# A change to a kernel

A Trainium2 kernel in raw Bass. Each change is traced through the code before it is run; then its result is given, and at the end why.

## The inputs

From the reference program:

~~~python
D_MODEL = 1024
BATCH = 1
SEQ = 512
DEPTH = 2
PLE_DIM = 256
HEAD_DIM = 64
N_Q_HEADS = 16
N_KV_HEADS = 4
Q_PER_KV = N_Q_HEADS // N_KV_HEADS
WINDOW = 128
BLOCK = 128
ROPE_THETA = 10000.0
ATT_Q = N_Q_HEADS * HEAD_DIM
ATT_KV = N_KV_HEADS * HEAD_DIM
RW_HEADS = 16
RW_HEAD = 64
RW_DIM = RW_HEADS * RW_HEAD
DECAY_RANK = 64
ICLR_RANK = 64
GATE_RANK = 160
RW_SHIFT_COLS = 3 * RW_DIM + DECAY_RANK + ICLR_RANK + GATE_RANK
D_IN = ATT_Q + 2 * ATT_KV + RW_SHIFT_COLS + 2 * D_MODEL
FFN_DIM = 2816
CONV_W = 3
NORM_EPS = 1e-6
GN_EPS = 64e-5
POOL_WINDOWS = (2, 4, 8, 16)
N_POOL_GROUPS = len(POOL_WINDOWS)
POOL_GROUP_DIM = D_MODEL // 8
POOL_DIM = N_POOL_GROUPS * POOL_GROUP_DIM
N_HEADS = D_MODEL // 128
QK_NOPE = 64
QK_ROPE = 32
V_DIM = 64
Q_LORA = 384
KV_LORA = 256
ATTN_DIM = N_HEADS * V_DIM
Q_BLOCK = 128
D_FF = 4 * D_MODEL
N_MOD = 6
EPS = 1e-6
IN_SPLITS = (POOL_DIM, Q_LORA, KV_LORA, QK_ROPE, D_MODEL, D_MODEL)
D_IN_2 = sum(IN_SPLITS)
def setup_inputs(seed=0):
    out = dict(first_inputs(seed))
    for name, value in second_inputs(seed + 1).items():
        if name != "x":
            out[name + "_2"] = value
    return out
def setup_inputs(seed=0):
    import zlib
    import numpy as np
    out = dict(_drawn_inputs(seed))
    spreads = {}
    factors = {'att_sinks': 4.512,
     'rw_gn_b': 5.179,
     'conv_b': 4.865,
     'ln1_g_2': 8.0,
     'ln2_g_2': 8.0,
     'b_ada_2': 6.409,
     'q_norm_g_2': 8.0,
     'w_uq_2': 5.505,
     'kv_norm_g_2': 8.0,
     'w_uk_2': 6.332,
     'pool_scale_2': 8.0,
     'final_g_2': 2.828}
    for name, (base, spread) in spreads.items():
        noise = np.random.default_rng([zlib.crc32(name.encode()), seed]).standard_normal(out[name].shape)
        drawn = base * np.exp(spread * noise) if base else spread * noise
        out[name] = __import__('jax').numpy.asarray(drawn.astype(out[name].dtype))
    for name, factor in factors.items():
        out[name] = (out[name] * factor).astype(out[name].dtype)
    return out
~~~

## The kernel

This version passes the check below. Parts that the changes do not touch are left out, as marked.

~~~python
from contextlib import ExitStack
import numpy as np
import concourse.bass as bass
from concourse import mybir
# ... lines 5 to 14 stand in the diff
D = 1024
KD = D // P
LAYERS = 2
UNIT = 1024
RAW = 2
SLOTS = 3
LEAD = 2
PART = 8
GRING = 12
# ... lines 24 to 28 left out
HEADS, KV, HD = 16, 4, 64
PAIRS = 8
FFN = 2816
FT = FFN // P
# ... lines 33 to 36 left out
CB = 64
NEG = -1e30
# ... lines 39 to 44 left out
PAR1 = {}
# ... lines 46 to 49 left out
    PAR1[_name] = _at
# ... lines 51 to 66 left out
class Steps:
    def __init__(self, *names, first=None):
        self.at = {n: i + 1 for i, n in enumerate(names)}
        self.first = {n: i + 1 for i, n in enumerate(first or names)}
        self.n = len(names)
        assert set(self.first) == set(self.at)
    def __call__(self, turn, name):
        return turn * self.n + self.at[name] if turn else self.first[name]
def semaphores(ctx, nc, names):
    made = [ctx.enter_context(nc.semaphore(n)) for n in names]
# ... lines 77 to 127 left out
        last = column_sums(pe, b, b["sq"][:, i % 2], False, i == KD - 1)
# ... lines 129 to 134 left out
        last = pe.transpose(b["rstd"][:, c * P:(c + 1) * P], rt[:, c:c + 1].broadcast_to([P, P]), b["c"]("ident"))
# ... lines 136 to 147 left out
def split_matmuls(pe, ps, left, right, n, start=True, stop=True):
    last = None
# ... lines 150 to 156 left out
def columns_of(unit, n, at=0, width=P, j=0, m=P):
    def part(x):
# ... lines 159 to 174 left out
class HighParts:
    def __init__(self, s, b, freed):
        self.s, self.b, self.freed, self.u = s, b, freed, LEAD
    def upto(self, act, n):
        while self.u < min(n, len(self.freed) + self.b["leads"]):
# ... lines 180 to 183 left out
            act.activation(self.b["Whi"][:, weight_slot(self.b, u)], self.b["raw"][:, raw_slot(self.b, u)], ACT.Copy).then_inc(self.s["w_hi"], 1)
# ... lines 185 to 187 left out
def low_parts(pool, s, b, first, end, pieces=1):
    for u in range(max(first, LEAD), end):
        pool.wait_ge(s["w_hi"], u - LEAD + 1)
        slot = weight_slot(b, u)
        for i in range(pieces):
            part = slice(i * UNIT // pieces, (i + 1) * UNIT // pieces)
            last = pool.tensor_tensor(b["Wlo"][:, slot, part], b["raw"][:, raw_slot(b, u), part], b["Whi"][:, slot, part].bitcast(F32), SUB)
        last.then_inc(s["w_lo"], 1)
# ... lines 196 to 235 left out
def split_act(act, s, name, b, high, n, shift=None, extra=None):
    for i in range(n):
# ... lines 238 to 240 left out
        if shift:
            act.activation(high[:, i], b["t2"][:, i % 2], ACT.Identity, bias=shift(i)).then_inc(s[name + "_hi"], 1)
        else:
            act.activation(high[:, i], b["t2"][:, i % 2], ACT.Copy).then_inc(s[name + "_hi"], 1)
# ... lines 245 to 304 left out
PREP_V = Steps("c0", "c1", "c2", "c3", "cm", "fe", "cx", "kkr", "big", "rn", "kk", "b", "na", "nr", "kf", "ks", "rk",
# ... lines 306 to 324 left out
POST_V = Steps("bv", "d", "rr", "rw", "yn", "ya", "o", "og", "yh", "yl")
# ... lines 326 to 361 left out
    banks, before, last = {}, {}, {}
# ... lines 363 to 376 left out
        last[bank] = key
# ... lines 378 to 404 left out
def half(h):
    return slice(64 * h, 64 * h + 64)
# ... lines 407 to 410 left out
def rwkv_gemm_pe(pe, s, b, ring, p, x, part=0, parts=1):
# ... lines 412 to 417 left out
    last = split_matmuls(pe, rwkv_bank(b, "g", p, x), (lambda k: high(at + k), lambda k: low(at + k)),
                         tiles_of(b["hh"][:, at:at + n], b["hl"][:, at:at + n]), n, start=part == 0, stop=part == parts - 1)
    if part == parts - 1:
        last.then_inc(s["gemm_p"], 1)
def early_query_pe(pe, s, b, ring, i, part=0, parts=1):
# ... lines 423 to 428 left out
    last = split_matmuls(pe, rwkv_bank(b, "q", i), (lambda k: high(at + k), lambda k: low(at + k)),
                         tiles_of(b["hh"][:, at:at + n], b["hl"][:, at:at + n]), n, start=part == 0, stop=part == parts - 1)
# ... lines 431 to 440 left out
        ps = claim(pe, s, b, "g", p, y)
        split_matmuls(pe, ps, columns_of(w, n, at=j * P), tiles_of(b["loh"][:, first:3], b["lol"][:, first:3]), n) \
# ... lines 443 to 451 left out
        last = pe.transpose(ps[:, c * P:(c + 1) * P], wide[:, c * P:(c + 1) * P], b["c"]("ident"))
# ... lines 453 to 458 left out
    ps = claim(pe, s, b, "ssq", p)
# ... lines 460 to 462 left out
    ps = claim(pe, s, b, "rn", p)
# ... lines 464 to 482 left out
    ps = b["ps"][:, TR_BANK[x]]
    for c in range(BLK):
        blk = src[:, c] if x == "trA" else src[:, c * P:(c + 1) * P]
        last = pe.transpose(ps[:, c * P:(c + 1) * P], blk, b["c"]("ident"))
# ... lines 487 to 510 left out
    ps = b["ps"][:, BANK_GV]
# ... lines 512 to 543 left out
def rwkv_tail_pe(pe, s, b, ring, p):
# ... lines 545 to 572 left out
    ps = b["ps"][:, BANK_M]
# ... lines 574 to 578 left out
    ps = b["ps"][:, BANK_N]
    for c in range(3):
# ... lines 581 to 583 left out
        for h in range(2):
            last = pe.matmul(into[h], b["Kt"][:, c, half(h)], b["Vt"][:, c, vhalf(h)], start=False, stop=True,
                             skip_group_check=True)
    last.then_inc(s["tail_p"], 1)
    for h in range(2):
        for c in range(BLK):
            pe.matmul(b["ps"][:, BANK_RY + h, c * P:(c + 1) * P], b["Wm"][:, h, c], b["TB"][:, h, c, 1], start=c == 0, stop=False,
                      skip_group_check=True)
# ... lines 592 to 608 left out
    ps = claim(pe, s, b, "t", p, "Y")
    pe.wait_ge(s["tail_v"], TAIL_V(p, "S3"))
    for c in (1, 2, 3):
        last = pe.matmul(ps[:, c * P:(c + 1) * P], b["N"][:, c - 1], b["RY"][:, c * P:(c + 1) * P], start=True, stop=True)
# ... lines 613 to 616 left out
    ps = claim(pe, s, b, "post", p, x)
    if x == "bonus":
        pe.wait_ge(s["prep_v"], PREP_V(p, "rk"))
        last = pe.matmul(ps, b["c"]("bdswap"), b["rk"][:, p % 2], start=True, stop=True)
    elif x == "mean":
        pe.wait_ge(s["tail_v"], TAIL_V(p, "Y"))
        last = pe.matmul(ps, b["c"]("bd"), b["y"][:], start=True, stop=True)
    elif x == "var":
        pe.wait_ge(s["post_a"], POST_A(p, "sq"))
        last = head_sums(pe, ps, b["ysq"], b)
    else:
        pe.wait_ge(s["post_v"], POST_V(p, "rw"))
        last = head_spread(pe, ps, b["ysq"], b)
    last.then_inc(s["post_p"], 1)
def unit1(p, x):
    return 3 + 4 * p + ("rkLv" if p else "krLv").index(x)
def rwkv_ev_act(act, s, b, p, names):
    for x in names:
# ... lines 635 to 639 left out
        elif x in "wa":
            dst, bias = {"w": (b["wS"], "w0"), "a": (b["aS"], "a0")}[x]
# ... lines 642 to 659 left out
    for dst, src, k in ((b["en"], b["cm"], DECAY), (b["cm"], b["cm"], -DECAY), (b["cum"], b["cum"], -DECAY)):
# ... lines 661 to 665 left out
def rwkv_front_act(act, s, b, p, x):
    act.wait_ge(s["front_p"], FRONT_P(p, x))
    ps = b["ps"][:, TR_BANK[x]]
# ... lines 669 to 671 left out
    else:
        dst = {"trB": b["Bt"], "trK": b["Kt"], "trV": b["Vt"]}[x]
# ... lines 674 to 695 left out
    for x, dst, bank, u in (("U", wm, BANK_U, 0), ("Z", b["Zs"], BANK_Z, 1), ("L", wm, BANK_U, 1)):
# ... lines 697 to 701 left out
        ps = b["ps"][:, BANK_N].rearrange("k (c v) -> k c v", v=P)
# ... lines 703 to 724 left out
def rwkv_mix_dve(dve, s, b, p, names="rkv"):
    dst = {"r": b["r"][:], "k": b["k"][:], "v": b["v"][:, p % 2]}
# ... lines 727 to 749 left out
def rwkv_prep1_dve(dve, s, b, p):
    done = lambda x: dve.wait_ge(s["prep_v"], PREP_V(p, x))
# ... lines 752 to 765 left out
def rwkv_rn_dve(dve, s, b, p):
    done = lambda x: dve.wait_ge(s["prep_v"], PREP_V(p, x))
# ... lines 768 to 771 left out
def rwkv_prep2_dve(dve, s, b, p):
    done = lambda x: dve.wait_ge(s["prep_v"], PREP_V(p, x))
# ... lines 774 to 798 left out
def rwkv_prep3_dve(dve, s, b, p):
    done = lambda x: dve.wait_ge(s["prep_v"], PREP_V(p, x))
# ... lines 801 to 810 left out
def rwkv_front_dve(dve, s, b, p):
    mask = b["c"]("tmask").rearrange("j (x t) -> j x t", x=1).broadcast_to([P, 2, 256])
    for i in range(8):
        m, cc, h = i // 4, i // 2 % 2, i % 2
        dve.wait_ge(s["front_p"], FRONT_P(p, f"T{i}"))
        dst = (b["TB"], b["TK"])[m][:, h, 2 * cc:2 * cc + 2].rearrange("j c a t -> j c (a t)")
        dve.tensor_tensor(dst, b["ps"][:, T_BANK[i]].rearrange("j (c x) -> j c x", c=2), mask, MUL) \
# ... lines 818 to 831 left out
def rwkv_inv_dve(dve, s, b, p, between):
    ident = b["c"]("identc").rearrange("j (x t) -> j x t", x=1).broadcast_to([P, BLK, CB])
# ... lines 834 to 847 left out
                dve.tensor_tensor(b["X"][:, h], b["X"][:, h], b["ps"][:, 4 + h, 0:BLK * CB], ADD).then_inc(s["inv_v"], 1)
# ... lines 849 to 851 left out
def rwkv_tail_dve(dve, s, b, p):
# ... lines 853 to 857 left out
    ps = b["ps"][:, BANK_M]
    for c in (1, 2):
        for h in range(2):
            cols = slice(c * P + 64 * h, c * P + 64 * h + 64)
            dve.scalar_tensor_tensor(out=b["M"][half(h), c - 1, half(h)], in0=b["c"]("ident")[half(h), half(h)],
                                     scalar=b["f"][half(h), q, c:c + 1], in1=ps[half(h), cols], op0=MUL, op1=ADD) \
# ... lines 864 to 866 left out
        ps = b["ps"][:, BANK_RY + h]
# ... lines 868 to 891 left out
def rwkv_out_dve(dve, s, b, p):
    done = lambda x: dve.wait_ge(s["post_v"], POST_V(p, x))
    dve.wait_ge(s["post_p"], POST_P(p, "rr"))
    done("d")
    ps = rwkv_bank(b, "post", p, "rr")
# ... lines 897 to 901 left out
def rwkv_out2_dve(dve, s, b, p):
    done = lambda x: dve.wait_ge(s["post_v"], POST_V(p, x))
    done("o")
    ps = rwkv_bank(b, "post", p, "rr")
# ... lines 906 to 912 left out
def rwkv_store_act(act, s, b, p):
    act.wait_ge(s["post_v"], POST_V(p, "yl"))
    act.dma_start(b["park_yh"][p], b["yh"][:].bitcast(F32)).then_inc(s["y_out"], 16)
    act.dma_start(b["park_yl"][p], b["yl"][:].bitcast(F32)).then_inc(s["y_out"], 16)
def rwkv_pe(pe, s, b, ring):
# ... lines 918 to 920 left out
    split_product(pe, claim(pe, s, b, "lo", 2), w, b).then_inc(s["lo_mm"], 1)
# ... lines 922 to 926 left out
    for part in range(1, 4):
# ... lines 928 to 971 left out
def rwkv_act(act, s, b, high):
    def low_rank(i):
        act.wait_ge(s["lo_mm"], i + 1)
        act.activation(b["zp"][:, i, 1:TOK + 1], b["ps"][:, i], ACT.Copy).then_inc(s["lo_z"], 1)
    def bent(i, rows, func):
        act.wait_ge(s["lo_mix"], i + 1)
        act.activation(b["lo"][rows, i], b["lo"][rows, i], func).then_inc(s["lo_act"], 1)
    def low_high(i):
        act.wait_ge(s["lo_act"], i + 1)
        act.activation(b["loh"][:, i], b["lo"][:, i], ACT.Copy).then_inc(s["lo_hi"], 1)
# ... lines 982 to 1044 left out
def rwkv_dve(dve, s, b):
    def mixed(i):
        dve.wait_ge(s["lo_z"], i + 1)
        dve.tensor_tensor(b["dz"][:, i], b["zp"][:, i, 0:TOK], b["zp"][:, i, 1:TOK + 1], SUB).then_inc(s["lo_d"], 1)
        dve.wait_ge(s["lo_d"], i + 1)
        dve.scalar_tensor_tensor(out=b["lo"][:, i], in0=b["dz"][:, i], scalar=b["p"]("mu", i),
                                 in1=b["zp"][:, i, 1:TOK + 1], op0=MUL, op1=ADD).then_inc(s["lo_mix"], 1)
    def low(i):
        dve.wait_ge(s["lo_hi"], i + 1)
        dve.tensor_tensor(b["lol"][:, i], b["lo"][:, i], b["loh"][:, i].bitcast(F32), SUB).then_inc(s["lo_lo"], 1)
# ... lines 1055 to 1126 left out
def rwkv_buffers(ctx, nc, b):
    def sb(name, *shape, dt=F32):
        b[name] = ctx.enter_context(nc.sbuf_tensor(name, [P, *shape], dt))
# ... lines 1130 to 1134 left out
    with ExitStack() as low:
        b["qz"] = low.enter_context(nc.sbuf_tensor("qz", [P, QEARLY, TOK], F32))
# ... lines 1137 to 1147 left out
    sb("AG", BLK, 2, P)
    sb("TB", 2, BLK, 2, P)
    sb("TK", 2, BLK, 2, P)
    sb("Wm", 2, BLK, P)
    sb("M", 2, P)
    sb("N", 3, P)
    sb("rtc", 2 * BLK)
    sb("sdc", 2 * BLK)
    b["ysq"], b["dd"] = b["yl"][:].bitcast(F32), b["y"][:]
# ... lines 1157 to 1166 stand in the diff
    h = tiles_of(b["hh"], b["hl"])
    def turned(i):
        pe.wait_ge(s["q_z"], i + 1)
        if i >= 2:
            pe.wait_ge(s["rope_v"], ROPE_V(i - 2, "t2"))
        pe.matmul(b["ps"][:, 4 + i % 2], b["c"]("perm1"), unturned(b, i), start=True, stop=True).then_inc(s["perm_p"], 1)
    for i in range(QEARLY, 10):
        w = ring.take(pe)
        if i == 8:
            pe.wait_ge(s["q_z"], QEARLY)
        if i == 9:
            pe.wait_ge(s["post_v"], POST_V(PAIRS - 1, "yl"))
        split_matmuls(pe, b["ps"][:, i % 4], columns_of(w, KD), h, KD).then_inc(s["qkv_p"], 1)
        turned(2 * (i - QEARLY))
        turned(2 * (i - QEARLY) + 1)
    pe.wait_ge(s["q_z"], 10)
    for u in range(2):
        if u == 1:
            turned(8)
            turned(9)
        w = ring.take(pe)
        for t in range(BLK):
            left = [lambda k, x=x: x[:, 4 * u + k, t * P:(t + 1) * P] for x in (b["hh"], b["hl"])]
            split_matmuls(pe, b["ps"][:, t, 0:256], left, columns_of(w, 4, width=256, m=256), 4, start=u == 0, stop=u == 1) \
# ... lines 1191 to 1227 stand in the diff
                    kv = 2 * (m // 4) + h
                    last = pe.matmul(b["ps"][half(h), 6 + m % 2, n * P:(n + 1) * P],
# ... lines 1230 to 1235 stand in the diff
        act.wait_ge(s["qkv_p"], i + 1)
        if i >= QEARLY + 2:
            act.wait_ge(s["perm_p"], i - 1)
            act.wait_ge(s["rope_v"], ROPE_V(i - 2, "t1"))
        if i == QEARLY:
            act.wait_ge(s["y_out"], 32 * PAIRS)
        act.activation(b["zr"][:, i % 2], b["ps"][:, i % 4], ACT.Copy).then_inc(s["q_z"], 1)
    for u in (45, 46):
        high.around(act, u)
    table_act(act, b, "exp", ACT.Exp)
# ... lines 1246 to 1280 stand in the diff
def attention_dve(dve, s, b):
    for i in range(10):
        dve.wait_ge(s["q_z"], i + 1)
        if i >= 2:
            dve.wait_ge(s["rope_v"], ROPE_V(i - 2, "q"))
        dve.tensor_tensor(b["t1"][:, i % 2], unturned(b, i), b["cos"][:], MUL).then_inc(s["rope_v"], 1)
        dve.wait_ge(s["perm_p"], i + 1)
# ... lines 1288 to 1334 stand in the diff
def gated_pe(pe, s, b, ring, sources):
    for t in range(4):
        for i, (src, ready) in enumerate(sources):
            if t == 0 and ready:
                pe.wait_ge(*ready)
            for j in range(2):
                w = ring.take(pe)
                if t:
                    pe.wait_ge(*((s["gate_a"], 4 * (t - 1) + 2 * i + j + 1) if i < 2 else
                                 (s["gate_v"], MIX_V(t - 1, "ab"[i - 2] + str(j)))))
                split_matmuls(pe, b["ps"][:, 2 * i + j], columns_of(w, KD), src, KD).then_inc(s["gate_p"], 1)
def mixed_high_act(act, s, b, first, end):
    act.wait_ge(s["gate_p"], 8 * 3 + 4)
    for i in range(first, end):
        act.wait_ge(s["gate_v"], MIX_V(i // 2, f"m{i % 2}"))
        act.activation(b["hh"][:, i], b["mixed"][:, i], ACT.Copy).then_inc(s["mx_hi"], 1)
def mixed_low_dve(dve, s, b, first, end):
    for i in range(first, end):
        dve.wait_ge(s["mx_hi"], i + 1)
        dve.tensor_tensor(b["hl"][:, i], b["mixed"][:, i], b["hh"][:, i].bitcast(F32), SUB).then_inc(s["mx_lo"], 1)
# ... lines 1355 to 1387 left out
        last = split_matmuls(pe, ps, columns_of(w, 1, at=k * P), tiles_of(b["hh"][:, k:k + 1], b["hl"][:, k:k + 1]), 1,
                             start=k == 0, stop=k == KD - 1)
    return last
def split_pair(pe, ready, banks, units, b, done):
    for k in range(KD):
        pe.wait_ge(ready, k + 1)
        for ps, w in zip(banks, units):
            last = split_matmuls(pe, ps, columns_of(w, 1, at=k * P), tiles_of(b["hh"][:, k:k + 1], b["hl"][:, k:k + 1]), 1,
                                 start=k == 0, stop=k == KD - 1)
            if k == KD - 1:
                last.then_inc(done, 1)
def project_pe(pe, s, b, ring, done, copied, ready, name, later=None):
    for m in range(KD):
# ... lines 1401 to 1403 left out
        elif m >= 2:
# ... lines 1405 to 1409 left out
            split_product(pe, b["ps"][:, m % 4], w, b).then_inc(done, 1)
    summed_squares_pe(pe, s, b, name)
def copy_act(act, b, mm, copied, dst, high, first, after, n=8, func=ACT.Copy):
    for m in range(n):
        high.around(act, first + m)
        act.wait_ge(mm, m + 1)
        act.activation(dst[:, m], b["ps"][:, m % 4], func).then_inc(copied, 1)
# ... lines 1417 to 1425 left out
def scale_dve(dve, s, b, done, src, dst, gain, n=KD):
    for i in range(n):
        scaled(dve, b, src, gain)(i, dst[:, i]).then_inc(done, 1)
UP_A = Steps("ca", "cb")
UP_V = Steps("a1", "a2", "b1", "b2")
def ffn_order(tiles, part_units):
    order, at = [], []
    u = 0
    def add(key, n=1):
# ... lines 1435 to 1443 left out
        for q, part in enumerate(parts):
# ... lines 1445 to 1466 left out
    split_matmuls(pe, b["ps"][:, down_bank(i, tiles)], columns_of(w, n), right, n).then_inc(s["dn_p"], 1)
# ... lines 1468 to 1508 left out
            last = split_matmuls(pe, b["ps"][:, down_bank(i, tiles)], left, right, end - first, start=first == 0, stop=end == n)
            if end == n:
                last.then_inc(s["dn_p"], 1)
def ffn_act(act, s, b, high, first):
# ... lines 1513 to 1515 left out
    def g_high(i):
# ... lines 1517 to 1519 left out
        act.activation(b["gh"][:, i % GRING], b["ps"][:, 2 * (i % 2)], ACT.Copy).then_inc(s["g_hi"], 1)
    for key in FFN1[0]:
        high.around(act, first + FFN1[1][key])
        if key[0] == "up":
# ... lines 1524 to 1530 left out
            act.activation(b["acc"][:, slot], b["ps"][:, slot], ACT.Identity, scale=b["p"]("cw2", j * FT + i),
                           bias=b["p"]("cb", j * FT + i)).then_inc(s["up_a"], 1)
# ... lines 1533 to 1546 left out
    ps = b["ps"][:, down_bank(i, FT)]
# ... lines 1548 to 1551 left out
def ffn_dve(dve, s, b):
# ... lines 1553 to 1557 left out
    def g_low(i):
        dve.wait_ge(s["g_hi"], i + 1)
        dve.tensor_tensor(b["gl"][:, i % GRING], b["ps"][:, 2 * (i % 2)], b["gh"][:, i % GRING].bitcast(F32), SUB).then_inc(s["g_lo"], 1)
    for at, key in enumerate(FFN1[0]):
        if at == MODS + SUM_LAG + 1:
            dve.wait_ge(s["m_p"], MODS)
            dve.tensor_copy(b["mods"][:, b["layer"]], b["ps"][:, b["norm_bank"], 0:MODS]).then_inc(s["mods_v"], 1)
# ... lines 1565 to 1600 left out
AT_ATT = 3 + 4 * PAIRS
AT_GATE = AT_ATT + 12
AT_WO = AT_GATE + 32
AT_FFN = AT_WO + KD
AT_E = AT_FFN + FFN1[2]
AT_PG = AT_E + 2
UNITS1 = AT_PG + KD
def enter_layer(b, layer, units, next_units):
    b["layer"], b["units"], b["next_units"] = layer, units, next_units
# ... lines 1610 to 1613 left out
def first_block(nc, b, stream, stream_after, ple, ada, positions):
    names = ["tb2" + x for x in TABLE_SEMS] + ["tab_out", "n1_sp"] + \
        [f"ada_in{i}" for i in range(ADA)] + ["md_v", "m_p", "mods_v"] + [f"w_in{i}" for i in range(RAW)] + ["w_hi", "w_lo", "ple_in", "zeroed", "x_out", "x_back"] + \
        norms("n2", "n3", "n4", "n5", "nx") + [n + x for n in ("h1", "h2") for x in SPLIT_SEMS] + \
        ["res1", "res2", "res3"] + RWKV_SEMS + ATT_SEMS + ["gate_p", "gate_a", "gate_v", "mx_hi", "mx_lo", "wo_p", "wo_z"] + \
        ["up_p", "up_a", "up_v", "up_ge", "up_g", "g_hi", "g_lo", "dn_p", "dn_v", "p_hi", "p_lo", "e_p", "e_z",
         "h3_hi", "h3_lo", "pg_p", "pg_z", "pg_v"]
    with ExitStack() as ctx:
        s, every = semaphores(ctx, nc, names)
        def sb(into, name, *shape, dt=F32):
            b[name] = into.enter_context(nc.sbuf_tensor(name, [P, *shape], dt))
        sb(ctx, "hh", KD, TOK, dt=F32R)
        sb(ctx, "hl", KD, TOK, dt=F32R)
        b["p"] = lambda name, i: b["par"][:, b["layer"], PAR1[name] + i:PAR1[name] + i + 1]
        with ExitStack() as c:
            rwkv_buffers(c, nc, b)
        with ExitStack() as c:
            for name, *shape in (("t1", 2, TOK), ("t2", 2, TOK), ("sq", 2, TOK), ("sacc", TOK)):
                sb(c, name, *shape)
            with ExitStack() as c2:
                for name in ("aoh", "aol"):
# ... lines 1635 to 1642 stand in the diff
                    sb(c3, "mixed", KD, TOK)
                    sb(c3, "sg", 4, TOK)
                    sb(c3, "tab_tb2", 4, TOK)
            with ExitStack() as c2:
                sb(c2, "yT", KD, TOK)
                with ExitStack() as c3:
                    for name in ("gh", "gl"):
                        sb(c3, name, GRING, TOK, dt=F32R)
                    for name, *shape in (("acc", 4, TOK), ("ada", ADA, UNIT), ("macc", 2, ADA_W)):
                        sb(c3, name, *shape)
                with ExitStack() as c3:
                    sb(c3, "pT", 2, TOK)
                    sb(c3, "ph", 2, TOK, dt=F32R)
                    sb(c3, "pl", 2, TOK, dt=F32R)
                    sb(c3, "eT", KD, TOK)
# ... lines 1658 to 1660 left out
        for layer in range(LAYERS):
            enter_layer(b, layer, stream[layer], stream[layer + 1] if layer + 1 < LAYERS else stream_after[0])
            with nc.Block() as block:
                @block.sync
                def _(sp):
                    sp.dma_start(b["park_x"], b["xT"][:]).then_inc(s["x_out"], 16)
                    stream_loads(sp, s, b, LEAD, AT_ATT + 8)
# ... lines 1668 to 1670 left out
                    stream_loads(sp, s, b, AT_ATT + 8, AT_GATE + 2)
                    sp.wait_ge(s["ao_lo"], PAIRS)
                    sp.dma_start(b["tab_tb2"][:, 1].bitcast(I32), positions.broadcast_to([P, TOK])).then_inc(s["tb2_pos"], 16)
                    stream_loads(sp, s, b, AT_GATE + 2, AT_FFN)
                    def beside(u):
# ... lines 1676 to 1680 left out
                        if 0 <= m < MODS:
                            ada_load(sp, s, b, ada, layer, m)
                    stream_loads(sp, s, b, AT_FFN, AT_E + 2, beside)
                    sp.wait_ge(*ffn_done)
                    sp.dma_start(b["pT"][:], ple[layer]).then_inc(s["ple_in"], 16)
                    stream_loads(sp, s, b, AT_E + 2, UNITS1 + b["leads"])
                    sp.wait_ge(s["tab_out"], 32)
                @block.gpsimd
                def _(pool):
                    low_parts(pool, s, b, 0, 3)
                    pool.wait_ge(s["h1_lo"], KD)
                    for t in (b["zp"][:, :, 0:1], b["M"][:], b["N"][:], b["fe"][:]):
# ... lines 1693 to 1699 stand in the diff
                    for i in range(KD):
                        if i == 4:
                            low_parts(pool, s, b, AT_PG + 1, AT_PG + 2)
                        pool.wait_ge(s["h3_hi"], i + 1)
                        pool.tensor_tensor(b["hl"][:, i], b["xT"][:, i], b["hh"][:, i].bitcast(F32), SUB).then_inc(s["h3_lo"], 1)
                    low_parts(pool, s, b, AT_PG + 2, UNITS1 + b["leads"])
                @block.tensor
                def _(pe):
                    ring = Ring(s, b)
# ... lines 1709 to 1713 left out
                    gated_pe(pe, s, b, ring, ((h, None), (h, None), (tiles_of(b["aoh"], b["aol"]), (s["ao_lo"], PAIRS)),
                                              (tiles_of(b["yrh"], b["yrl"]), (s["y_back"], 32 * PAIRS))))
# ... lines 1716 to 1728 left out
                        split_matmuls(pe, b["ps"][:, m % 4], columns_of(w, 2, width=512, j=m % 4 * P), tiles_of(b["ph"], b["pl"]), 2) \
# ... lines 1730 to 1736 left out
                def _(act):
# ... lines 1738 to 1764 left out
                    act.activation(b["ph"][:], b["pT"][:], ACT.Copy).then_inc(s["p_hi"], 1)
                    for m in range(KD):
                        high.around(act, AT_E + m // 4)
                        act.wait_ge(s["e_p"], m + 1)
                        act.activation(b["eT"][:, m], b["ps"][:, m % 4], ACT.Copy).then_inc(s["e_z"], 1)
                        act.wait_ge(s["res2"], 2 * m + 2)
                        act.activation(b["hh"][:, m], b["xT"][:, m], ACT.Copy).then_inc(s["h3_hi"], 1)
# ... lines 1772 to 1814 left out
SOFT2_V = Steps(*[f"a{n}" for n in range(4)], *[f"x{n}" for n in range(4)], "ng")
NORM2_V = Steps("rd", "p0", "p1", "p2", "p3")
# ... lines 1817 to 1823 left out
KOFF = [0, 1, 3, 6]
# ... lines 1825 to 1839 left out
def second_pe(pe, s, b):
# ... lines 1841 to 1865 left out
    def turned(i):
        pe.wait_ge(s["uq_z"], i + 1)
        pe.wait_ge(s["z_z"], 9 if i else 8)
        pe.matmul(b["ps"][:, 2 + i], b["c"]("perm2"), b["zr2"][:, i], start=True, stop=True).then_inc(s["perm_p"], 1)
# ... lines 1870 to 1886 left out
    def scores(h):
        for n in range(BLK):
            if h:
                pe.wait_ge(s["soft_v"], SOFT2_V(h - 1, f"a{n}"))
            pe.matmul(b["ps"][:, n, 0:(n + 1) * P], b["qh"][0:QK, h, n * P:(n + 1) * P], b["kh2"][0:QK, h, 0:(n + 1) * P],
                      start=True, stop=True).then_inc(s["score_p"], 1)
    w = ring.take(pe)
    right = [x[:, 0:1024].rearrange("p (k n) -> p k n", k=KVT) for x in w]
    for t in range(BLK):
        pe.wait_ge(*((s["uq_z"], copied(8 + t)) if t < 2 else (s["uv_z"], t - 1)))
        left = [lambda k, x=x: x[:, k, t * P:(t + 1) * P] for x in (b["ckh"], b["ckl"])]
        split_matmuls(pe, b["ps"][:, 4 + t % 2], left, tiles_of(*right), KVT).then_inc(s["uv_p"], 1)
        if t == 1:
            pe.wait_ge(s["rope_v"], Q_V(1, "q3"))
# ... lines 1901 to 1904 left out
    for h in range(H2):
        if h + 2 < H2:
            scores(h + 2)
        for n in range(BLK):
            pe.wait_ge(s["pn_v"], NORM2_V(h, f"p{n}"))
            if n >= 2 or h:
                pe.wait_ge(s["pt_a"], 4 * h + n - 1)
# ... lines 1912 to 1914 left out
            last.then_inc(s["tr_p"], 1)
        if h % 2 == 0 and h >= 4:
            pe.wait_ge(s["ao_lo"], h // 2 - 1)
        for n in range(BLK):
            pe.wait_ge(s["pt_a"], 4 * h + n + 1)
# ... lines 1920 to 1922 left out
        last.then_inc(s["pv_p"], 1)
# ... lines 1924 to 1955 left out
                    split_matmuls(pe, b["ps"][:, 4 + g], columns_of(w, 1, at=g * P), tiles_of(b["poolh"][:, g:g + 1], b["pooll"][:, g:g + 1]), 1) \
# ... lines 1957 to 1969 left out
def second_act(act, s, b, freed):
# ... lines 1971 to 1973 left out
    def z_copy(i):
# ... lines 1975 to 1978 left out
        else:
            dst = b["cq"][:, i] if i < 3 else b["ckv"][:, i - 3] if i < 5 else b["u"][:, i - 6, 16:16 + TOK]
# ... lines 1981 to 2001 left out
    for i in range(10):
        high.around(act, Q_UNIT[i])
        act.wait_ge(s["q_p"], i + 1)
        ps = b["ps"][:, Q_BANK[i]]
        if i < 2:
            act.activation(b["zr2"][:, i], ps, ACT.Copy).then_inc(s["uq_z"], 1)
        else:
            dst, h = (b["qh"], 2 * (i - 2)) if i < 6 else (b["kh2"], 2 * (i - 6))
# ... lines 2010 to 2016 left out
    def exps(h):
        act.wait_ge(s["soft_v"], SOFT2_V(h, "ng"))
        if h >= 2:
            act.wait_ge(s["pn_v"], NORM2_V(h - 2, "rd"))
        for n in range(BLK):
            cols = slice(KOFF[n] * P, (KOFF[n] + n + 1) * P)
            act.activation(b["sm2"][:, h % 3, cols], b["sm2"][:, h % 3, cols], ACT.Exp, scale=SCALE2, bias=b["ng2"][:, h % 2, n:n + 1],
                           accum_out=b["sum2"][:, h % 2, n:n + 1]).then_inc(s["soft_a"], 1)
    def out_high(j):
        act.wait_ge(s["pv_p"], 2 * j + 2)
        act.activation(b["aoh"][:, j], b["ps"][:, 6 + j % 2], ACT.Copy).then_inc(s["ao_hi"], 1)
# ... lines 2028 to 2081 left out
def second_dve(dve, s, b):
# ... lines 2083 to 2114 left out
    def soft(h):
        q = h % 2
        if h >= 3:
            dve.wait_ge(s["tr_p"], 4 * (h - 2))
        for n in range(BLK):
            cols = slice(KOFF[n] * P, (KOFF[n] + n + 1) * P)
            dve.wait_ge(s["score_p"], 4 * h + n + 1)
            dve.tensor_tensor(b["sm2"][:, h % 3, cols], b["ps"][:, n, 0:(n + 1) * P], b["c"]("cmask")[:, (3 - n) * P:TOK], ADD) \
                .then_inc(s["soft_v"], 1)
        for n in range(BLK):
            cols = slice(KOFF[n] * P, (KOFF[n] + n + 1) * P)
            dve.wait_ge(s["soft_v"], SOFT2_V(h, f"a{n}"))
            dve.tensor_reduce(b["ng2"][:, q, n:n + 1], b["sm2"][:, h % 3, cols], AX.X, MAX).then_inc(s["soft_v"], 1)
        dve.wait_ge(s["soft_v"], SOFT2_V(h, "x3"))
        dve.tensor_scalar(b["ng2"][:, q], b["ng2"][:, q], -SCALE2, None, MUL).then_inc(s["soft_v"], 1)
    def out_low(j):
        dve.wait_ge(s["ao_hi"], j + 1)
        dve.tensor_tensor(b["aol"][:, j], b["ps"][:, 6 + j % 2], b["aoh"][:, j].bitcast(F32), SUB).then_inc(s["ao_lo"], 1)
    soft(0)
    soft(1)
    for h in range(H2):
# ... lines 2136 to 2139 left out
        for n in range(BLK):
            cols = slice(KOFF[n] * P, (KOFF[n] + n + 1) * P)
# ... lines 2142 to 2188 left out
def second_pool(pool, s, b):
# ... lines 2190 to 2199 left out
    for g, w in enumerate(WINDOWS):
# ... lines 2201 to 2204 left out
        for k in range(g + 1):
            lag, start, dst = 1 << k, 2 << k, b["win"][:, k % 2]
# ... lines 2207 to 2231 left out
        def sb(into, name, *shape, dt=F32):
            b[name] = into.enter_context(nc.sbuf_tensor(name + "_2", [P, *shape], dt))
# ... lines 2234 to 2258 left out
                    sb(c3, "aoh", 4, TOK, dt=F32R)
                    sb(c3, "aol", 4, TOK, dt=F32R)
# ... lines 2261 to 2271 left out
        for layer in range(LAYERS):
# ... lines 2273 to 2296 left out
def final_norm(nc, b, out):
    with ExitStack() as ctx:
        s, every = semaphores(ctx, nc, ["n1_sp", "y_done", "out_done"])
# ... lines 2300 to 2321 left out
def ktiles(w, cols=slice(None)):
# ... lines 2323 to 2326 left out
def layout1(a):
    L = LAYERS
# ... lines 2329 to 2332 left out
    q0, k0, v0, r0, g0 = 0, 1024, 1280, 1536, 1536 + 3360
# ... lines 2334 to 2337 left out
    last = np.zeros((L, P, KD, P), np.float32)
# ... lines 2339 to 2345 left out
        of = {"r": tile(w, rw + p * P), "k": tile(w, rw + 1024 + p * P),
              "L": unit_of(np.concatenate([a["rw_w2"][:, :, c], none], 1), np.concatenate([none, a["rw_a2"][:, :, c]], 1),
                           g2[:, :P, c], rows_up(g2[:, P:, c])), "v": tile(wv, p * P)}
# ... lines 2349 to 2369 left out
    sink = a["att_sinks"][:, order].reshape(L, 8, 1, 2)
    sink = np.broadcast_to(sink, (L, 8, BLK, 2)).reshape(L, 1, 64)
    cw = a["conv_w"]
    cols = {"mix_pre": a["norm_mix_pre"], "mu": mu_all, "w0": a["rw_w0"], "a0": a["rw_a0"], "kk": a["rw_k_k"],
# ... lines 2374 to 2379 left out
def layout2(a):
    L = LAYERS
# ... lines 2382 to 2384 left out
    last = np.zeros((L, P, KD, P), np.float32)
# ... lines 2386 to 2403 left out
    cols = {"ln1": a["ln1_g_2"], "ln2": a["ln2_g_2"], "bada": a["b_ada_2"], "qn": a["q_norm_g_2"], "kvn": a["kv_norm_g_2"],
# ... lines 2405 to 2451 left out
def prologue(nc, b, x, const, final_gain, cond, positions, units, params, params2):
    with ExitStack() as ctx:
        s, every = semaphores(ctx, nc, ["x_in0", "x_in1", "early_in", "const_in", "gain_in", "c_in", "silu_a", "par_in", "w_in0", "w_in1", "w_hi", "w_lo"] + norms("nx") +
# ... lines 2455 to 2458 left out
        with nc.Block() as block:
            @block.sync
            def _(sp):
                sp.dma_start(b["tab_tb1"][:, 1].bitcast(I32), positions.broadcast_to([P, TOK])).then_inc(s["tb1_pos"], 16)
# ... lines 2463 to 2466 left out
                for layer in range(LAYERS):
                    sp.dma_start(b["par"][:, layer], params[layer]).then_inc(s["par_in"], 16)
                    sp.dma_start(b["par2"][:, layer], params2[layer]).then_inc(s["par_in"], 16)
# ... lines 2470 to 2479 left out
            def _(act):
# ... lines 2481 to 2487 left out
                for i in range(KD):
                    act.wait_ge(s[f"x_in{i // 4}"], 16 * 4)
                    norm_square_act(act, s, b, "nx", i, b["xT"][:, i])
                    if i in (4, 6):
                        u = i // 2 - 2
                        act.wait_ge(s[f"w_in{u}"], 16)
                        act.activation(b["Whi"][:, u], b["raw"][:, u], ACT.Copy).then_inc(s["w_hi"], 1)
# ... lines 2495 to 2498 left out
            def _(pool):
                for u in range(LEAD):
                    pool.wait_ge(s["w_hi"], u + 1)
                    pool.tensor_tensor(b["Wlo"][:, u], b["raw"][:, u], b["Whi"][:, u].bitcast(F32), SUB).then_inc(s["w_lo"], 1)
            @block.vector
            def _(dve):
                dve.wait_ge(s["early_in"], 16)
                angle_steps(dve, s, b, "tb1", "freq1", list(ANGLE.at))
                next_root_dve(dve, s, b)
        clear_all(nc, every)
def shared_buffers(ctx, nc):
    b = {}
    for name, *shape in (("const", NCONST), ("fin", KD), ("cact", KD), ("rt", BLK), ("rtn", BLK), ("warm", len(WARM)), ("cos", TOK), ("sin", TOK)):
        b[name] = ctx.enter_context(nc.sbuf_tensor(name, [P, *shape], F32))
    with ExitStack() as c:
        for name, *shape in (("TM", 2, 2, BLK * CB), ("X", 2, BLK * CB), ("XT", 2, BLK * CB), ("Wc", 2, BLK * CB), ("Zs", 2, TOK), ("TD", 2, BLK * CB)):
            b[name] = c.enter_context(nc.sbuf_tensor(name, [P, *shape], F32))
    b["xT"] = ctx.enter_context(nc.sbuf_tensor("xT", [P, KD, TOK], F32))
    for name, *shape in (("par", LAYERS, NPAR1), ("par2", LAYERS, NPAR2), ("mods", LAYERS, MODS), ("raw", RAW, UNIT)):
        b[name] = ctx.enter_context(nc.sbuf_tensor(name, [P, *shape], F32))
    for name in ("Whi", "Wlo"):
        b[name] = ctx.enter_context(nc.sbuf_tensor(name, [P, SLOTS, UNIT], F32R))
    b["slot0"], b["raw0"] = 0, 0
    b["park_x"] = nc.dram_tensor("park_x", [P, KD, TOK], F32, kind="Internal").ap()
    b["park_tab"] = nc.dram_tensor("park_tab", [P, 2, TOK], F32, kind="Internal").ap()
# ... lines 2524 to 2526 left out
    b["ps"] = ctx.enter_context(nc.psum_tensor("ps", [P, 8, TOK], F32))
    b["rstd"] = b["ps"][:, 6]
    ends = list(CONST.values())[1:] + [NCONST]
# ... lines 2530 to 2532 left out
def build(nc, t, out):
    with ExitStack() as ctx:
        b = shared_buffers(ctx, nc)
# ... lines 2536 to 2552 left out
~~~

## The check

Each version is built for the chip and then run in the instruction-level simulator with its race detector on. The run must end, and the outputs must be finite and agree with the reference within bounds. A version can fail by a data race, a semaphore race, a deadlock, NaN or inf, wrong values, a read of memory that it has not written, or a refusal by the build. The simulator fills memory that was never written with NaN and refuses most reads of bytes that still belong to an earlier tile.

## Change 1, to the kernel above

~~~diff
--- before.py
+++ after.py
@@ -5,10 +5,11 @@
 F32 = mybir.dt.float32
 F32R = mybir.dt.float32r
 I32 = mybir.dt.int32
+BF16 = mybir.dt.bfloat16
 ACT = mybir.ActivationFunctionType
 ALU = mybir.AluOpType
 AX = mybir.AxisListType
-ADD, SUB, MUL, MAX = ALU.add, ALU.subtract, ALU.mult, ALU.max
+ADD, SUB, MUL, MAX, MIN = ALU.add, ALU.subtract, ALU.mult, ALU.max, ALU.min
 P = 128
 TOK = 512
 BLK = 4
@@ -1157,10 +1158,10 @@
     b["RY"] = b["sqk"]
     b["lo"] = b["ar"][:].rearrange("p q c a t -> p (q c a t)").rearrange("p (i t) -> p i t", t=TOK)
 ROPE_V = Steps("t1", "t2", "q")
-SOFT_V = Steps("m0", *[f"a{n}{h}" for n in range(4) for h in range(2)], "mx", "ml", "ng", "sk")
-NORMP_V = Steps("den", "rd", "pn")
+SOFT_V = Steps("x0", "g0", "x1", "g1", "sk")
+NORMP_V = Steps("den", "rd")
 SOFT_A = Steps(*[f"e{i}" for i in range(8)], "es")
-ATT_SEMS = ["ao_hi", "ao_lo", "y_back", "qkv_p", "q_z", "v_z", "perm_p", "rope_v", "score_p", "soft_v", "soft_a", "tr_p", "pt_a", "pv_p", "normp_v"]
+ATT_SEMS = ["ao_hi", "ao_lo", "y_back", "qkv_p", "q_z", "v_z", "perm_p", "rope_v", "mask_g", "score_p", "sink_v", "soft_v", "soft_a", "tr_p", "pt_a", "pt_v", "pv_p", "normp_v", "normp_g"]
 def unturned(b, i):
     return b["qz"][:, i] if i < QEARLY else b["zr"][:, i % 2]
 def attention_pe(pe, s, b, ring):
@@ -1191,37 +1192,33 @@
                 .then_inc(s["qkv_p"], 1)
     pe.wait_ge(s["rope_v"], ROPE_V(9, "q"))
     pe.wait_ge(s["v_z"], 4)
-    def scores(m):
-        for nn in range(2):
-            for n in (2 * nn, 2 * nn + 1):
-                for h in range(2):
-                    if m and n % 2 == 0:
-                        pe.wait_ge(s["soft_v"], SOFT_V(m - 1, f"a{2 * nn + 1}{h}"))
-                    lo = 0 if n else P
-                    last = pe.matmul(b["ps"][:, 2 * h + nn, n % 2 * 256 + lo:n % 2 * 256 + 256],
-                                     b["qk"][half(h), m, n * P:(n + 1) * P],
-                                     b["qk"][half(h), 8 + m // 4, (n - 1) * P + lo:(n + 1) * P], start=True, stop=True)
-                    if n % 2:
-                        last.then_inc(s["score_p"], 1)
-    scores(0)
-    scores(1)
-    for m in range(PAIRS):
-        if m + 2 < PAIRS:
-            scores(m + 2)
-        pe.wait_ge(s["normp_v"], NORMP_V(m, "pn"))
-        for n in range(BLK):
-            if n >= 2 or m:
-                pe.wait_ge(s["pt_a"], 4 * m + n - 1)
+    def scores(m, nn):
+        if m:
+            pe.wait_ge(s["soft_a"], SOFT_A(m - 1, f"e{4 * nn + 3}"))
+        for h in range(2):
+            pe.matmul(b["ps"][:, 2 * nn + h], b["identb"][:], b["amaskb"][:, nn], start=True, stop=False, skip_group_check=True)
+        for n in (2 * nn, 2 * nn + 1):
+            lo = 0 if n else P
             for h in range(2):
-                for kb in range(2):
-                    if n or kb:
-                        last = pe.transpose(b["ps"][:, 4 + n % 2, (2 * h + kb) * P:(2 * h + kb + 1) * P],
-                                            b["sm"][:, m % 3, 2 * n + h, kb * P:(kb + 1) * P], b["c"]("ident"))
-            last.then_inc(s["tr_p"], 1)
-        if m >= 2:
+                last = pe.matmul(b["ps"][:, 2 * nn + h, n % 2 * 256 + lo:n % 2 * 256 + 256],
+                                 b["qk"][half(h), m, n * P:(n + 1) * P],
+                                 b["qk"][half(h), 8 + m // 4, (n - 1) * P + lo:(n + 1) * P], start=False, stop=True, skip_group_check=True)
+        last.then_inc(s["score_p"], 1)
+    def turned_probabilities(m, n):
+        pe.wait_ge(s["normp_g"], 2 * m + n // 2 + 1)
+        if n >= 2 or m:
+            pe.wait_ge(*((s["pt_v"] if n % 2 else s["pt_a"]), 2 * m + n // 2))
+        for h in range(2):
+            for kb in range(2):
+                if n or kb:
+                    last = pe.transpose(b["ps"][:, 4 + n % 2, (2 * h + kb) * P:(2 * h + kb + 1) * P],
+                                        b["sm"][:, m % 3, 2 * n + h, kb * P:(kb + 1) * P], b["c"]("ident"))
+        last.then_inc(s["tr_p"], 1)
+    def values(m, nn):
+        if nn == 0 and m >= 2:
             pe.wait_ge(s["ao_lo"], m - 1)
-        for n in range(BLK):
-            pe.wait_ge(s["pt_a"], 4 * m + n + 1)
+        for n in (2 * nn, 2 * nn + 1):
+            pe.wait_ge(*((s["pt_v"] if n % 2 else s["pt_a"]), 2 * m + n // 2 + 1))
             kbs = (0, 1) if n else (1,)
             for kb in kbs:
                 for h in range(2):
@@ -1230,6 +1227,18 @@
                                      b["vtok"][:, n - 1 + kb, kv * HD:(kv + 1) * HD], b["PT"][:, n, 2 * h + kb],
                                      start=kb == kbs[0], stop=kb == 1)
         last.then_inc(s["pv_p"], 1)
+    pe.wait_ge(s["mask_g"], 6)
+    scores(0, 0)
+    scores(0, 1)
+    for m in range(PAIRS):
+        for nn in range(2):
+            if m + 1 < PAIRS:
+                scores(m + 1, nn)
+            if nn or m:
+                values(*((m, 0) if nn else (m - 1, 1)))
+            turned_probabilities(m, 2 * nn)
+            turned_probabilities(m, 2 * nn + 1)
+    values(PAIRS - 1, 1)
 def attention_act(act, s, b, high):
     for i in range(QEARLY, 10):
         high.around(act, AT_ATT + i)
@@ -1246,35 +1255,40 @@
     for t in range(BLK):
         act.wait_ge(s["qkv_p"], 15 + t)
         act.activation(b["vtok"][:, t], b["ps"][:, t, 0:256], ACT.Copy).then_inc(s["v_z"], 1)
-    def exps(m):
-        act.wait_ge(s["soft_v"], SOFT_V(m, "ng"))
-        if m >= 2:
+    def exps(m, nn):
+        act.wait_ge(s["soft_v"], SOFT_V(m, f"g{nn}"))
+        if m >= 2 and nn == 0:
             act.wait_ge(s["normp_v"], NORMP_V(m - 2, "den"))
-        for i in range(8):
-            act.activation(b["sm"][:, m % 3, i], b["sm"][:, m % 3, i], ACT.Exp, scale=HD ** -0.5, bias=b["ng"][:, m % 2, i:i + 1],
-                           accum_out=b["sum"][:, m % 2, i:i + 1]).then_inc(s["soft_a"], 1)
-        act.wait_ge(s["soft_v"], SOFT_V(m, "sk"))
-        act.activation(b["sk"][:, m % 2], b["sk"][:, m % 2], ACT.Exp).then_inc(s["soft_a"], 1)
+        if m >= 3 and nn == 0:
+            act.wait_ge(s["tr_p"], 4 * (m - 2))
+        for i in range(4 * nn, 4 * nn + 4):
+            n, h = i // 2, i % 2
+            act.activation(b["sm"][:, m % 3, i], b["ps"][:, 2 * nn + h, n % 2 * 256:n % 2 * 256 + 256], ACT.Exp, scale=HD ** -0.5,
+                           bias=b["ng"][:, m % 2, i:i + 1], accum_out=b["sum"][:, m % 2, i:i + 1]).then_inc(s["soft_a"], 1)
+        if nn:
+            act.wait_ge(s["soft_v"], SOFT_V(m, "sk"))
+            act.activation(b["sk"][:, m % 2], b["sk"][:, m % 2], ACT.Exp).then_inc(s["soft_a"], 1)
     def out_high(m):
-        act.wait_ge(s["pv_p"], m + 1)
+        act.wait_ge(s["pv_p"], 2 * m + 2)
         act.activation(b["aoh"][:, m], b["ps"][:, 6 + m % 2], ACT.Copy).then_inc(s["ao_hi"], 1)
-    exps(0)
+    exps(0, 0)
+    exps(0, 1)
     for m in range(PAIRS):
-        if m + 1 < PAIRS:
-            exps(m + 1)
-        if m:
-            out_high(m - 1)
-        for n in range(BLK):
-            act.wait_ge(s["tr_p"], 4 * m + n + 1)
+        for nn in range(2):
+            if m + 1 < PAIRS:
+                exps(m + 1, nn)
+            act.wait_ge(s["tr_p"], 4 * m + 2 * nn + 1)
             if m:
-                act.wait_ge(s["pv_p"], m)
-            ps = b["ps"][:, 4 + n % 2].rearrange("k (x q) -> k x q", q=P)
-            if n:
-                act.activation(b["PT"][:, n], ps, ACT.Copy).then_inc(s["pt_a"], 1)
+                act.wait_ge(s["pv_p"], 2 * (m - 1) + nn + 1)
+            ps = b["ps"][:, 4].rearrange("k (x q) -> k x q", q=P)
+            if nn:
+                act.activation(b["PT"][:, 2], ps, ACT.Copy).then_inc(s["pt_a"], 1)
             else:
-                act.activation(b["PT"][:, n, 1:4:2], ps[:, 1:4:2], ACT.Copy).then_inc(s["pt_a"], 1)
+                act.activation(b["PT"][:, 0, 1:4:2], ps[:, 1:4:2], ACT.Copy).then_inc(s["pt_a"], 1)
+            if m and nn == 0:
+                out_high(m - 1)
     out_high(PAIRS - 1)
-    act.wait_ge(s["normp_v"], NORMP_V(PAIRS - 1, "pn"))
+    act.wait_ge(s["normp_g"], 2 * PAIRS)
     for p in range(PAIRS):
         act.dma_start(b["yrh"][:, p].bitcast(F32), b["park_yh"][p]).then_inc(s["y_back"], 16)
         act.dma_start(b["yrl"][:, p].bitcast(F32), b["park_yl"][p]).then_inc(s["y_back"], 16)
@@ -1288,47 +1302,65 @@
         dve.tensor_tensor(b["t2"][:, i % 2], b["ps"][:, 4 + i % 2], b["sin"][:], MUL).then_inc(s["rope_v"], 1)
         dve.wait_ge(s["rope_v"], ROPE_V(i, "t2"))
         dve.tensor_tensor(b["qk"][:, i], b["t1"][:, i % 2], b["t2"][:, i % 2], ADD).then_inc(s["rope_v"], 1)
-    mask = b["c"]("amask")
-    def soft(m):
+    sink = b["par"][:, b["layer"], PAR1["sink"]:PAR1["sink"] + 64]
+    dve.tensor_scalar(b["nsink"][:], sink, -1.0, None, MUL).then_inc(s["sink_v"], 1)
+    dve.wait_ge(s["sink_v"], 1)
+    def highest(m, nn):
+        q, cols = m % 2, slice(4 * nn, 4 * nn + 4)
+        dve.wait_ge(s["score_p"], 2 * m + nn + 1)
+        dve.tensor_reduce(b["mx"][:, q, cols].rearrange("p (n h) -> p h n", h=2),
+                          b["ps"][:, 2 * nn:2 * nn + 2].rearrange("p h (n k) -> p h n k", k=256), AX.X, MAX).then_inc(s["soft_v"], 1)
+        dve.wait_ge(s["soft_v"], SOFT_V(m, f"x{nn}"))
+        dve.scalar_tensor_tensor(out=b["ng"][:, q, cols], in0=b["mx"][:, q, cols], scalar=-HD ** -0.5,
+                                 in1=b["nsink"][:, 8 * m + 4 * nn:8 * m + 4 * nn + 4], op0=MUL, op1=MIN).then_inc(s["soft_v"], 1)
+    def sinks(m):
         q = m % 2
-        done = lambda x: dve.wait_ge(s["soft_v"], SOFT_V(m, x))
-        if m >= 3:
-            dve.wait_ge(s["tr_p"], 4 * (m - 2))
-        dve.memset(b["sm"][:, m % 3, 0:2, 0:P], NEG).then_inc(s["soft_v"], 1)
-        for n in range(BLK):
-            for h in range(2):
-                dve.wait_ge(s["score_p"], 4 * m + 2 * (n // 2) + h + 1)
-                lo = 0 if n else P
-                dve.tensor_tensor(b["sm"][:, m % 3, 2 * n + h, lo:256], b["ps"][:, 2 * h + n // 2, n % 2 * 256 + lo:n % 2 * 256 + 256],
-                                  mask[:, lo:256], ADD).then_inc(s["soft_v"], 1)
-        done("a31")
-        dve.tensor_reduce(b["mx"][:, q], b["sm"][:, m % 3], AX.X, MAX).then_inc(s["soft_v"], 1)
-        done("mx")
-        sink = b["par"][:, b["layer"], PAR1["sink"] + 8 * m:PAR1["sink"] + 8 * m + 8]
-        dve.scalar_tensor_tensor(out=b["mx"][:, q], in0=b["mx"][:, q], scalar=HD ** -0.5, in1=sink, op0=MUL, op1=MAX) \
-            .then_inc(s["soft_v"], 1)
-        done("ml")
-        dve.tensor_scalar(b["ng"][:, q], b["mx"][:, q], -1.0, None, MUL).then_inc(s["soft_v"], 1)
-        dve.tensor_tensor(b["sk"][:, q], sink, b["mx"][:, q], SUB).then_inc(s["soft_v"], 1)
-    def out_low(m):
-        dve.wait_ge(s["ao_hi"], m + 1)
-        dve.tensor_tensor(b["aol"][:, m], b["ps"][:, 6 + m % 2], b["aoh"][:, m].bitcast(F32), SUB).then_inc(s["ao_lo"], 1)
-    soft(0)
-    soft(1)
-    for m in range(PAIRS):
+        dve.wait_ge(s["soft_v"], SOFT_V(m, "g1"))
+        if m >= 2:
+            dve.wait_ge(s["normp_g"], 2 * (m - 1))
+        dve.tensor_tensor(b["sk"][:, q], b["ng"][:, q], b["nsink"][:, 8 * m:8 * m + 8], SUB).then_inc(s["soft_v"], 1)
+    def denominators(m):
         q = m % 2
         dve.wait_ge(s["soft_a"], SOFT_A(m, "es"))
         dve.tensor_tensor(b["sk"][:, q], b["sk"][:, q], b["sum"][:, q], ADD).then_inc(s["normp_v"], 1)
         dve.wait_ge(s["normp_v"], NORMP_V(m, "den"))
         dve.reciprocal(b["sk"][:, q], b["sk"][:, q]).then_inc(s["normp_v"], 1)
-        dve.wait_ge(s["normp_v"], NORMP_V(m, "rd"))
-        dve.tensor_tensor(b["sm"][:, m % 3], b["sm"][:, m % 3], b["sk"][:, q, :, None].broadcast_to([P, 8, 256]), MUL) \
-            .then_inc(s["normp_v"], 1)
-        if m + 2 < PAIRS:
-            soft(m + 2)
-        if m:
-            out_low(m - 1)
+    def out_low(m):
+        dve.wait_ge(s["ao_hi"], m + 1)
+        dve.tensor_tensor(b["aol"][:, m], b["ps"][:, 6 + m % 2], b["aoh"][:, m].bitcast(F32), SUB).then_inc(s["ao_lo"], 1)
+    highest(0, 0)
+    highest(0, 1)
+    sinks(0)
+    denominators(0)
+    for m in range(PAIRS):
+        for nn in range(2):
+            if m + 1 < PAIRS:
+                highest(m + 1, nn)
+                if nn:
+                    sinks(m + 1)
+            if m and nn:
+                out_low(m - 1)
+            dve.wait_ge(s["tr_p"], 4 * m + 2 * nn + 2)
+            if m:
+                dve.wait_ge(s["pv_p"], 2 * (m - 1) + nn + 1)
+            dve.tensor_copy(b["PT"][:, 2 * nn + 1].rearrange("k x q -> k (x q)"), b["ps"][:, 5]).then_inc(s["pt_v"], 1)
+        if m + 1 < PAIRS:
+            denominators(m + 1)
     out_low(PAIRS - 1)
+def attention_masks(pool, s, b):
+    pool.wait_ge(s["y_out"], 32 * PAIRS)
+    pool.tensor_copy(b["identb"][:], b["c"]("ident")).then_inc(s["mask_g"], 1)
+    pool.memset(b["amaskb"][:, 0, 0:P], NEG).then_inc(s["mask_g"], 1)
+    pool.tensor_copy(b["amaskb"][:, 0, P:256], b["c"]("amask")[:, P:256]).then_inc(s["mask_g"], 1)
+    for dst in (b["amaskb"][:, 0, 256:512], b["amaskb"][:, 1, 0:256], b["amaskb"][:, 1, 256:512]):
+        pool.tensor_copy(dst, b["c"]("amask")).then_inc(s["mask_g"], 1)
+def attention_pool(pool, s, b):
+    for m in range(PAIRS):
+        pool.wait_ge(s["normp_v"], NORMP_V(m, "rd"))
+        for nn in range(2):
+            part = b["sm"][:, m % 3, 4 * nn:4 * nn + 4]
+            pool.tensor_tensor(part, part, b["sk"][:, m % 2, 4 * nn:4 * nn + 4, None].broadcast_to([P, 4, 256]), MUL) \
+                .then_inc(s["normp_g"], 1)
 MIX_P = Steps("ga0", "ga1", "gb0", "gb1", "ya0", "ya1", "yb0", "yb1")
 MIX_A = Steps("ga0", "ga1", "gb0", "gb1")
 MIX_V = Steps("a0", "a1", "b0", "b1", "m0", "m1")
@@ -1635,8 +1667,10 @@
                     sb(c2, name, KD, TOK, dt=F32R)
                 with ExitStack() as c3:
                     for name, *shape in (("qk", 10, TOK), ("vtok", BLK, 256), ("zr", 2, TOK), ("sm", 3, 8, 256),
-                                         ("PT", BLK, 4, P), ("mx", 2, 8), ("ng", 2, 8), ("sk", 2, 8), ("sum", 2, 8)):
+                                         ("PT", BLK, 4, P), ("mx", 2, 8), ("ng", 2, 8), ("sk", 2, 8), ("sum", 2, 8), ("nsink", 64)):
                         sb(c3, name, *shape)
+                    sb(c3, "identb", P, dt=BF16)
+                    sb(c3, "amaskb", 2, TOK, dt=BF16)
                 with ExitStack() as c3:
                     for name in ("yrh", "yrl"):
                         sb(c3, name, KD, TOK, dt=F32R)
@@ -1693,7 +1727,11 @@
                         pool.memset(t, 0.0).then_inc(s["zeroed"], 1)
                     pool.wait_ge(s["x_out"], 16)
                     rwkv_pool(pool, s, b)
-                    low_parts(pool, s, b, unit1(PAIRS + 2, "r"), AT_E + 2)
+                    low_parts(pool, s, b, unit1(PAIRS + 2, "r"), AT_ATT + 8)
+                    attention_masks(pool, s, b)
+                    low_parts(pool, s, b, AT_ATT + 8, AT_GATE + 2)
+                    attention_pool(pool, s, b)
+                    low_parts(pool, s, b, AT_GATE + 2, AT_E + 2)
                     pool.wait_ge(s["p_hi"], 1)
                     pool.tensor_tensor(b["pl"][:], b["pT"][:], b["ph"][:].bitcast(F32), SUB).then_inc(s["p_lo"], 1)
                     low_parts(pool, s, b, AT_PG, AT_PG + 1)
~~~

### Trace

1. Hunks in order.
 - Header: adds `BF16` and `MIN`.
 - Step lists: `SOFT_V` becomes x0,g0,x1,g1,sk; `NORMP_V` becomes den,rd; semaphores `mask_g`, `sink_v`, `pt_v`, `normp_g` are added.
 - PE: scores go to bank `2*nn+h`, started by an identity-times-mask matmul; transposes use banks 4/5, values banks 6/7 in halves.
 - ACT: exps read PSUM directly; ACT copies even PT blocks.
 - DVE: maxima come from PSUM, and `nsink`, `MIN` and the odd PT copies are added.
 - Pool: builds the masks and multiplies `sm` by the reciprocal.
 - Allocation: `nsink`, `identb`, `amaskb`. Pool's `low_parts` is split around the new work.

2. Mask matmul: is it legal, and do the scores add to it? `identb` is bf16 [128,128] and `amaskb[:, nn]` bf16 [128,512], with fp32 output of 512 columns, exactly one bank. `start=True` on the whole bank sets the written bits of all columns and quadrants; the Trainium skill's PSUM page says a later matmul without the start flag adds where a bit is set. Score matmuls use `start=False`. Each of the two banks gets one start, so no second start clears bits. For n=0, columns 0:128 receive only the mask, -1e30, finite in bf16. Zero times -1e30 is zero, so no NaN. Heads h=0 and h=1 use different row tiles but different banks. Closed.

3. Mask contents: who writes the bytes? Pool issues six operations: identb, memset [0,0:128], copy [0,128:256], then [0,256:512], [1,0:256], [1,256:512]. All 1024 columns are covered, and PE waits `mask_g >= 6`. Pool touches SBUF only.

4. Indices. `highest` reduces banks 2nn, 2nn+1 as [P,h,n,256] to [P,2,2], stored through "(n h) -> h n", so column 4nn+2(n%2)+h. `exps` uses i=2n+h with bank 2nn+h: for i=7, n=3, h=1, bank 3, columns 256:512. They agree. `sink` is laid out as 8 per m over (BLK,2), matching `nsink[8m+4nn]`. `min(-0.125*mx, -sink)` equals minus the old maximum; `-HD ** -0.5` parses as -(0.125). `sk = ng - nsink` is sink minus maximum, as before.

5. Score bank reuse. `scores(m+1,0)` waits for `SOFT_A(m,"e3")` = 9m+4; ACT's e3 followed the wait on g0, which followed DVE's x0. Both readers are finished before PE overwrites banks 0,1. The nn=1 case waits for e7, 9m+8. `score_p` is 2m+nn+1 after the fourth score matmul, and the skill's TensorE page has matmuls completing in program order. Closed.

6. Small buffers. `ng`/`mx` slot m%2: `highest(m,0)` follows scores behind e3(m-1), after all exps of m-2. `sum`: `exps(m,0)` waits for den(m-2). `sk`: `sinks(m)` waits `normp_g >= 2(m-1)`, both Pool halves of m-2. RAW pairs x→g, g1→sk, den→rd each carry a wait. `sm` slot m%3: for m=3 ACT waits `tr_p >= 4`, all transposes of m=0, which had waited for Pool's product. The removed `memset` of the masked block is replaced by exp of -1e30, written as 0 for i=0,1.

7. Transposes and PT. (0,0) and (0,1) wait only for `normp_g` 1. (0,2) waits `pt_a` 1, (0,3) `pt_v` 1; (7,3) waits `pt_v` 15. These match the prior copies from banks 4 and 5. PT[n] of m waits `pv_p >= 2(m-1)+nn+1`, the values that read the old contents. n=0 copies slots 1 and 3 only, and `values` at n=0 reads only kb=1. Bank 5 is written in all four slots for n=1,3. Closed.

8. Values banks 6/7: `values(m,0)`, m>=2, waits `ao_lo >= m-1`, so `out_low(m-2)` has read the bank. `out_high(m)` waits `pv_p` 2m+2. DVE's `out_low` comes after it.

9. Deadlock among the four queues. PE: scores(0,0),(0,1),(1,0), turned 0,1, scores(1,1), values(0,0), turned 2,3. DVE runs `denominators(0)` before any PT wait, so Pool can produce normp_g 1,2. ACT runs exps(1,0), copies PT0, then exps(1,1). DVE reaches `denominators(1)` after PT3; es(1) precedes ACT's wait for tr_p 3. At m=1, values(0,1) precedes turned(1,0), so ACT's pv_p 1 and out_high(0)'s pv_p 2 arrive. At m=7 no scores or exps remain and `values(7,1)` raises pv_p to 16. No cycle.

10. Pool placement: can Pool stall on weights before `attention_pool`? `unit1(10,"r")` is 43, equal to AT_ATT+8, so the first call is empty. The `y_out` wait depends on the last pair, not on units from 43. Pool then needs `w_hi` through unit 48 before attention. ACT calls `around(45)`, `around(46)`; the body is left out. The passing tail gives a clue: with ACT calls around(AT_E) and around(AT_E+1) at m=0 and m=4, Pool does AT_PG before the loop and AT_PG+1 at i=4, which fits a reach of u+2. Then around(46) produces 48, needing only unit 45 freed, which PE does before scores. SP also loads through 48 before its `ao_lo` wait. The body itself is unseen, but printed lines point to no stall.

11. Overlay and space. Beyond the shared base, t1..sacc take 14 KiB and aoh/aol 32; qk 20, vtok 4, zr 4, sm 24, PT 8, four small 0.25, nsink 0.25, identb 0.25, amaskb 2: ends at 108.75 KiB. The sibling scope printed below has yrh/yrl 32, mixed 16, sg 8, tab 8, ending at 110, so no higher peak is visible. First writes to the new bytes follow all of `y_out`: Pool waits directly, DVE through q_z 7 and later. Reuse: positions wait for `ao_lo` 8, after every mask read, values and Pool product; the yr DMAs follow pv_p 16 and normp_g 16. Closed.

12. Weighing: no data, count or value fault appears. The riskiest new access is PE's rewrite of score banks while DVE and ACT read them, closed by `SOFT_A(m - 1, f"e{4 * nn + 3}")`. The remaining doubts are the unseen reach of `around` and builder checks on the mixed bf16/fp32 group. The forecast is a pass.

Verdict before the run: it passes the check (chance of passing: 85 in 100).

### Result

The version passed the check. It also gave the right result on a Trainium2 chip.

## Why change 1 passed

A near version was refused by the build:

~~~text
AssertionError: ran out of SBUF while allocating tensor M (dt.float32[128, 2, 128]); need 1024B, have 480B (base=228864, top=229344)
  line 2575, in build: first_block(nc, b, t["stream1"], t["stream2"], t["ple"], t["ada"], t["pos2"])
  line 1661, in first_block: rwkv_buffers(c, nc, b)
  line 1153, in rwkv_buffers: sb("M", 2, P)
  line 1130, in sb: b[name] = ctx.enter_context(nc.sbuf_tensor(name, [P, *shape], dt))
~~~

From that version to this one (the hunks that bear on the fault; 3 others are left out):

~~~diff
--- before.py
+++ after.py
@@ -1228,6 +1228,5 @@
                                      start=kb == kbs[0], stop=kb == 1)
         last.then_inc(s["pv_p"], 1)
-    if b["layer"] == 0:
-        pe.wait_ge(s["mask_g"], 6)
+    pe.wait_ge(s["mask_g"], 6)
     scores(0, 0)
     scores(0, 1)
@@ -1350,4 +1349,5 @@
     out_low(PAIRS - 1)
 def attention_masks(pool, s, b):
+    pool.wait_ge(s["y_out"], 32 * PAIRS)
     pool.tensor_copy(b["identb"][:], b["c"]("ident")).then_inc(s["mask_g"], 1)
     pool.memset(b["amaskb"][:, 0, 0:P], NEG).then_inc(s["mask_g"], 1)
@@ -1670,4 +1670,6 @@
                                          ("PT", BLK, 4, P), ("mx", 2, 8), ("ng", 2, 8), ("sk", 2, 8), ("sum", 2, 8), ("nsink", 64)):
                         sb(c3, name, *shape)
+                    sb(c3, "identb", P, dt=BF16)
+                    sb(c3, "amaskb", 2, TOK, dt=BF16)
                 with ExitStack() as c3:
                     for name in ("yrh", "yrl"):
@@ -1726,7 +1728,7 @@
                     pool.wait_ge(s["x_out"], 16)
                     rwkv_pool(pool, s, b)
-                    if layer == 0:
-                        attention_masks(pool, s, b)
-                    low_parts(pool, s, b, unit1(PAIRS + 2, "r"), AT_GATE + 2)
+                    low_parts(pool, s, b, unit1(PAIRS + 2, "r"), AT_ATT + 8)
+                    attention_masks(pool, s, b)
+                    low_parts(pool, s, b, AT_ATT + 8, AT_GATE + 2)
                     attention_pool(pool, s, b)
                     low_parts(pool, s, b, AT_GATE + 2, AT_E + 2)
@@ -2547,6 +2549,4 @@
     for name, *shape in (("const", NCONST), ("fin", KD), ("cact", KD), ("rt", BLK), ("rtn", BLK), ("warm", len(WARM)), ("cos", TOK), ("sin", TOK)):
         b[name] = ctx.enter_context(nc.sbuf_tensor(name, [P, *shape], F32))
-    b["identb"] = ctx.enter_context(nc.sbuf_tensor("identb", [P, P], BF16))
-    b["amaskb"] = ctx.enter_context(nc.sbuf_tensor("amaskb", [P, 2, TOK], BF16))
     with ExitStack() as c:
         for name, *shape in (("TM", 2, 2, BLK * CB), ("X", 2, BLK * CB), ("XT", 2, BLK * CB), ("Wc", 2, BLK * CB), ("Zs", 2, TOK), ("TD", 2, BLK * CB)):
~~~

The near version broke on SBUF space. The masks add `identb` (128 × 2 = 256 B) and `amaskb` (2 × 512 × 2 = 2048 B) per partition, 2304 B together.

The near version allocated both in `shared_buffers`, so they stayed live under every scope. `rwkv_buffers` then failed at `M`, with 1024 B needed and 480 B left. From `M` on, the printed allocations are `M` 1024, `N` 1536, `rtc` 32 and `sdc` 32, or 2624 B. Removing 2304 B from the base leaves 480 + 2304 = 2784 B there, so they fit with 160 B over. This arithmetic is not a printed total.

The deciding rule comes from the message: an allocation must fit between base and top. The lines that keep it are `sb(c3, "identb", P, dt=BF16)` and `sb(c3, "amaskb", 2, TOK, dt=BF16)`. They place the masks in the attention scope, which closes before the `yrh` scope reuses the space. That scope ends lower than its `yrh` sibling, 108.75 against 110 KiB past the same start.

The move makes the masks share addresses with other scopes, so they are rebuilt each layer, after `pool.wait_ge(s["y_out"], 32 * PAIRS)`, and PE waits `mask_g` in every layer. No run of a version that lacks only those waits is shown.

The trace in hindsight. Step 11 decided the space question by showing that the attention scope stays below its sibling. It did not weigh the `rwkv_buffers` scope, where the near version's message shows no room for the masks; the build stopped there, so the message says nothing of the later scopes. That scope's listing is partly left out, and this change adds nothing to it.

Step 10 rested on a guess about the reach of `around`, whose body is left out. The pass settles that Pool does not stall there. The doubt in step 12 over the mixed bf16 and fp32 accumulation group is settled too: the build accepted it, and the chip run gave the right result.

To carry over. When a change adds SBUF buffers, check which scope holds them and add their bytes to every scope live at the same time. When they move to a scope that reuses addresses, check that they are rewritten each layer behind a wait on the earlier users.
